# A change to a kernel

A Trainium2 kernel in Tile. Each change is traced through the code before it is run; then its result is given, and at the end why.

## The inputs

From the reference program:

~~~python
D_MODEL = 2048
BATCH = 1
SEQ = 128
DEPTH = 1
DEC_BATCH = 1
DEC_SEQ = 256
PAST_LEN = 128
GRID_W = 64
HEAD_DIM = 128
W_A = D_MODEL // 4
W_B = D_MODEL // 4
W_C = D_MODEL // 4
W_D = D_MODEL // 4
N_HEADS_A = W_A // HEAD_DIM
N_HEADS_B = W_B // HEAD_DIM
N_GROUPS_D = 4
GROUP_D = W_D // N_GROUPS_D
POOL_WINDOWS = (2, 4, 8, 16)
CHUNK_A = 64
CHUNK_B = 128
CONV_W = 3
D_FF = 5632
EPS = 1e-6
SPLIT_SIZES = (W_A,) * 5 + (W_B,) * 2 + (W_C,) * 3 + (W_D,)
D_IN = sum(SPLIT_SIZES)
SPLIT_POINTS = [int(v) for v in np.cumsum(SPLIT_SIZES)[:-1]]
kernel_name = 'hymba_style_diffusion_hgrn2_sgu_conv_pool_step'
_first_inputs = setup_inputs
_narrow_inputs = setup_inputs
~~~

The reference program's inputs, by name, type and shape:

~~~text
x_prompt: float32 [1, 128, 2048]
x_sample: float32 [1, 256, 2048]
c: float32 [1, 2048]
state_hgrn: float32 [1, 1, 2, 4, 128, 128]
c_ctx: float32 [2048]
w_ada: float32 [1, 2048, 12288]
b_ada: float32 [1, 12288]
norm_mix: float32 [1, 2048]
norm_ffn: float32 [1, 2048]
w_in: float32 [1, 2048, 5632]
lb_logits: float32 [1, 2, 512]
hgrn_norm: float32 [1, 512]
sgu_norm: float32 [1, 512]
w_sgu: float32 [1, 4, 128, 128]
b_sgu: float32 [1, 4, 128]
w_conv_c: float32 [1, 3, 512]
w_pool: float32 [1, 4, 128, 128]
pool_scale: float32 [1, 512]
w_out: float32 [1, 2048, 2048]
w_up: float32 [1, 2048, 11264]
w_conv_ffn: float32 [1, 3, 11264]
w_down: float32 [1, 5632, 2048]
norm_final: float32 [2048]
~~~

## The kernel

This version passes the check below.

~~~python
import numpy as np
import concourse.bass as bass
import concourse.tile as tile
from concourse import mybir
from concourse._compat import with_exitstack
F32 = mybir.dt.float32
F32R = mybir.dt.float32r
U8 = mybir.dt.uint8
AF = mybir.ActivationFunctionType
ALU = mybir.AluOpType
PSUM = bass.MemoryType.PSUM
P = 128
D = 2048
KD = D // P
T = 384
TP = 128
TS = 256
NG = 3
D_FF = 5632
GRID_W = 64
EPS = 1e-6
RANGES = ((0, TP, 0), (TP, T, 1))
WINDOWS = (2, 4, 8, 16)
LEVELS = (1, 2, 4, 8, 16, 32, 64)
PAD = 8
PW = PAD + TP + 2 * PAD + TS + PAD
OFF = (PAD, PAD + TP + 2 * PAD)
W_V, W_GBV, W_U, W_DX, W_CC, W_CH, W_CB, W_H0 = range(8)
N_WIN = 11
DUOS = ((W_V, W_GBV), (W_U, W_DX))
ROUNDS = ((0, 2), (2, 6), (6, 16))
ADA_PE = ((3, (0, 1)), (4, (0,)))
ADA_LAST = (4, (1,))
ADA_HELD = 8
ADA_DVE = ((2, (0, 1, 2, 3)), (5, (0, 1, 2, 3)))
START = ((), ((1,), (2,)), ((3, 4), (5, 6), (7,)))
WARM = (6, 8)
START_DVE = (3,)
RATE2 = 1.1
PARTS = ((0, 16), (16, 14), (30, 14))
SMALLS = (
    ("c", 32), ("norm_mix", 16), ("norm_ffn", 16), ("norm_final", 16), ("b_ada", 96),
    ("hgrn_norm", 4), ("sgu_norm", 4), ("pool_scale", 4), ("lb", 8),
    ("wcc", 12), ("wcf", 264),
)
T_DMA = 1.46
TABLES = (AF.Silu, AF.Sigmoid, AF.Gelu_apprx_tanh, AF.Exp, AF.Sqrt)
T_MM = 0.165
T_MM512 = 0.218
class Engine:
    def __init__(self, eng, pipe, key, fixed, slow, fast, quick):
        self._e, self._p, self._k = eng, pipe, key
        self._f, self._s, self._q, self._quick = fixed, slow, fast, quick
    table = None
    def __getattr__(self, name):
        f = getattr(self._e, name)
        if name == "dma_start":
            return f
        rate = self._q if name in self._quick else self._s
        def call(*args, **kw):
            out = kw["out"] if "out" in kw else args[0]
            n = 1
            for d in out.shape[1:]:
                n *= d
            cost = self._f + rate * n
            if name == "activation":
                cost += 0.09 * any(not isinstance(kw.get(x, 0.0), float) for x in ("scale", "bias"))
                func = kw.get("func", args[2])
                if func in TABLES and func != self.table:
                    self.table, cost = func, cost + 1.28
            self._p.book(self._k, cost)
            return f(*args, **kw)
        return call
class Pipe:
    def __init__(self, nc, pools, look_dma, look_split, backlog):
        self.nc = nc
        self.V = Engine(nc.vector, self, "d", 0.075, 1.04e-3, 0.52e-3, ("tensor_copy", "tensor_scalar"))
        self.S = Engine(nc.scalar, self, "a", 0.1, 0.83e-3, 0.83e-3, ())
        self.pools = pools
        self.LD, self.LS = look_dma, look_split
        self.backlog = backlog
        self.chunks = []
        self.threads = []
        self.now = 0.0
        self.clock = {"d": 0.0, "a": 0.0, "q": 12.0}
        self.end = 0.0
    def add(self, **chunk):
        self.chunks.append(dict(chunk, n=len(self.chunks)))
    def book(self, key, cost):
        self.clock[key] = max(self.clock[key], self.now) + cost
        self.end = max(self.end, self.clock[key])
    def dma(self, c):
        raw = self.pools[self.home(c)].tile([P, 1024], F32, tag="raw", name="raw")
        self.nc.sync.dma_start(raw, c["src"])
        c["raw"] = raw
        self.clock["q"] = max(self.clock["q"], self.now) + T_DMA
        c["there"] = self.clock["q"] + 2.0
    until = 0
    def home(self, c):
        if c.get("spare") is not None:
            return "spare"
        if "home" not in c:
            c["home"] = "pairs" if self.turn % 9 % 2 and c["n"] < self.until else "raw"
            self.turn += 1
        return c["home"]
    turn = 0
    def split(self, c):
        if not c.get("split", True):
            return 0
        def gen():
            c["hi"] = self.pools["hi"].tile([P, 1024], F32R, tag="hi", name="whi")
            c["lo"] = self.pools["lo"].tile([P, 1024], F32R, tag="lo", name="wlo")
            self.S.copy(c["hi"], c["raw"])
            yield
            self.V.tensor_sub(c["lo"], c["raw"], c["hi"].bitcast(F32))
        c["gen"] = gen()
        self.threads.insert(sum(t[0] in self.splits for t in self.threads), [c["gen"], c["there"]])
        self.splits.append(c["gen"])
        return 1
    splits = []
    hold = True
    def spawn(self, gen, delay=0.0):
        self.threads.append([gen, self.clock[delay] + 0.1 if isinstance(delay, str) else self.now + delay])
    def start(self, gen):
        self.spawn(gen)
        self.step(self.threads[-1])
    def step(self, th):
        self.end = self.now
        try:
            wait = next(th[0])
        except StopIteration:
            self.threads.remove(th)
            if th[0] in self.splits:
                self.splits.remove(th[0])
            return False
        th[1] = self.clock[wait] + 0.1 if isinstance(wait, str) else max(self.end, self.now) + (wait or 0.1)
        return True
    def run_threads(self):
        for th in list(self.threads):
            own = th[0] in self.splits
            if own and self.hold:
                continue
            while th in self.threads and th[1] <= self.now and (own or max(self.clock["d"], self.clock["a"]) - self.now < self.backlog):
                self.step(th)
    def finish(self, gen=None):
        while True:
            left = [th for th in self.threads if gen is None or th[0] is gen]
            if not left:
                return
            for th in left:
                while self.step(th):
                    pass
    def run(self):
        n = len(self.chunks)
        nxt, ahead, loaded = 0, 0, 0
        for c in sorted((c for c in self.chunks if "early" in c), key=lambda c: c["early"]):
            self.dma(c)
        for i in range(-1, n):
            while loaded < n:
                if "early" in self.chunks[loaded]:
                    loaded += 1
                    continue
                first = self.chunks[loaded].get("spare")
                if first is not None and i < first:
                    break
                if first is None:
                    home = self.home(self.chunks[loaded])
                    if sum(c.get("home") == home for c in self.chunks[i + 1:loaded]) >= self.LD[home]:
                        break
                self.dma(self.chunks[loaded])
                loaded += 1
            while nxt < loaded and ahead < self.LS + (i >= 0):
                ahead += self.split(self.chunks[nxt])
                nxt += 1
            if i < 0:
                continue
            c = self.chunks[i]
            ahead -= c.get("split", True)
            if c.get("pre"):
                c["pre"]()
            if self.now < c["there"]:
                self.now = c["there"]
                self.run_threads()
            if c.get("gen"):
                self.finish(c["gen"])
            for cost in c["mm"](c):
                self.now += cost
                self.run_threads()
            self.chunks[i] = c = {"spare": c.get("spare"), "home": c.get("home")}
@with_exitstack
def trunk(ctx, tc, a, o):
    nc = tc.nc
    const = ctx.enter_context(tc.tile_pool(name="const", bufs=1))
    wp = ctx.enter_context(tc.tile_pool(name="wp", bufs=1))
    sp = ctx.enter_context(tc.tile_pool(name="sp", bufs=20))
    hp = ctx.enter_context(tc.tile_pool(name="hp", bufs=1))
    tmp = ctx.enter_context(tc.tile_pool(name="tmp", bufs=2))
    psa = ctx.enter_context(tc.tile_pool(name="psa", bufs=5, space=PSUM))
    psm = ctx.enter_context(tc.tile_pool(name="psm", bufs=3, space=PSUM))
    class WPool:
        def __init__(self, bufs):
            self.bufs = bufs
        def tile(self, *args, **kw):
            return wp.tile(*args, bufs=self.bufs, **kw)
    class Spare:
        def tile(self, shape, dtype, tag, name):
            return sp.tile(shape, dtype, tag="s", name=name)
    class Pairs:
        def tile(self, shape, dtype, tag, name):
            return big(name)
    pipe = Pipe(nc, {"spare": Spare(), "pairs": Pairs(), "raw": WPool(5), "hi": WPool(3), "lo": WPool(3)}, {"raw": 5, "pairs": 4}, 2, 2.5)
    V, S, G, PE, SY = pipe.V, pipe.S, nc.gpsimd, nc.tensor, nc.sync
    def slot(name, dtype=F32, shape=(P, 4, T)):
        return sp.tile(list(shape), dtype, tag="s", name=name)
    def row_tile(name):
        return tmp.tile([P, T], F32, name=name, tag="t", bufs=3)
    def wide(name):
        return hp.tile([P, 512], F32, name=name, tag="v2", bufs=4)
    def pair(name):
        return big(name)[:, 0:2 * T].rearrange("p (i t) -> p i t", i=2)
    def big(name):
        return hp.tile([P, 1024], F32, name=name, tag="kq", bufs=4)
    def acc(name):
        return psa.tile([P, 512], F32, tag="acc", name=name)
    def misc(name):
        return psm.tile([P, 512], F32, tag="m", name=name)
    def pe(cost, out, *args, **kw):
        PE.matmul(out, *args, **kw)
        pipe.now += cost
    n_small = sum(n for _, n in SMALLS)
    x = [slot(f"x{i}") for i in range(4)]
    sm = const.tile([P, n_small], F32, name="sm")
    posr = const.tile([P, 32], F32, name="posr")
    pos = wide("pos")
    misc_c = const.tile([P, 2 * P], F32, name="misc_c")
    def load_x(i, t, q):
        q.dma_start(t, a["xT"][i * 512:(i + 1) * 512].rearrange("(k p) t -> p k t", p=P))
    load_x(0, x[0], SY)
    SY.dma_start(posr, a["pos_r"].rearrange("p k c -> p (k c)"))
    SY.dma_start(sm, a["smalls"])
    S.dma_start(misc_c, a["misc"])
    load_x(1, x[1], SY)
    S.dma_start(pos, a["pos_c"].rearrange("p k c -> p (k c)"))
    load_x(2, x[2], SY)
    load_x(3, x[3], SY)
    ident = misc_c[:, 0:P]
    ones = misc_c[:, P:2 * P]
    one1 = misc_c[:, P:P + 1]
    at, off = {}, 0
    for name, n in SMALLS:
        at[name] = sm[:, off:off + n]
        off += n
    cvec = at["c"].rearrange("p (k v) -> p k v", v=2)
    b_ada = at["b_ada"].rearrange("p (i k) -> p i k", k=KD)
    wcc = at["wcc"].rearrange("p (m w) -> p m w", w=3)
    wcf = at["wcf"].rearrange("p (m w) -> p m w", w=3)
    eps = const.tile([P, 1], F32, name="eps")
    G.memset(eps, EPS)
    warm = const.tile([P, 1], F32, name="warm")
    mhalf = const.tile([P, 4], F32, name="mhalf")
    G.memset(mhalf, -0.5)
    masks = const.tile([P, 8, P], U8, name="masks")
    mix = {}
    sqacc = const.tile([P, T], F32, name="sqacc")
    mods = const.tile([P, 6, KD, 2], F32, name="mods")
    def late_constants():
        lower_bounds()
        for i in range(2):
            m = wide("mload")
            G.dma_start(m, a["masks"][:, 512 * i:512 * (i + 1)])
            V.tensor_copy(masks[:, 4 * i:4 * i + 4].rearrange("p l t -> p (l t)"), m)
    def mixer_weights():
        t = slot("mixw", shape=(P, 12, P))
        mix["wsT"], mix["wpl"], mix["bsg"] = t[:, 0:4], t[:, 4:8], t[:, 8:12]
        G.dma_start(mix["wsT"], a["w_sguT"].rearrange("h s p -> s h p"))
        G.dma_start(mix["wpl"], a["w_pool"].rearrange("g i o -> i g o"))
        G.dma_start(mix["bsg"], a["b_sgu"].rearrange("(o n) -> o n", o=1).to_broadcast([P, 512]).rearrange("q (h p) -> q h p", h=4))
    def mixer_state():
        mix["st0"] = slot("st0", shape=(P, 8, P))
        G.dma_start(mix["st0"], a["state"].rearrange("d h k v -> k (d h) v"))
    lb8 = at["lb"]
    lbt = const.tile([P, 4, 8], F32, name="lbt")
    lb, omlb = lbt[:, 0], lbt[:, 1]
    def lower_bounds():
        V.tensor_max(lbt[:, 0], lb8, lb8)
        V.tensor_sub(lbt[:, 1], lb8, lbt[:, 0])
        S.activation(lbt[:, 2], lbt[:, 1], AF.Exp)
        V.reciprocal(lbt[:, 3], lbt[:, 2])
        V.tensor_mul(lbt[:, 2], lbt[:, 2], lbt[:, 3])
        V.tensor_sub(lb, lbt[:, 2], lbt[:, 2])
        V.tensor_scalar(out=omlb, in0=lb, scalar1=-1.0, scalar2=1.0, op0=ALU.mult, op1=ALU.add)
    pick = const.tile([P, 64], F32, name="pick")
    G.memset(pick, 0.0)
    G.memset(pick[:, 31:32], 1.0)
    svp = const.tile([P, 64], F32, name="svp")
    V.memset(svp, 0.0)
    sv = svp[:, 0:2 * KD].rearrange("p (k v) -> p k v", v=2)
    S.activation(sv, cvec, AF.Silu)
    S.activation(warm, eps, AF.Sqrt)
    def mean_square_rows(ps, sq):
        for g in range(NG):
            pe(0.21, ps[:, g:g + 1], sq[:, g * P:(g + 1) * P], one1, start=True, stop=True)
    def rstd_of(ps, n, count, name):
        r = tmp.tile([P, n], F32, name=f"{name}_r")
        V.tensor_scalar(out=r, in0=ps[:, 0:n], scalar1=1.0 / count, scalar2=EPS, op0=ALU.mult, op1=ALU.add)
        q = tmp.tile([P, n], F32, name=f"{name}_q")
        G.tensor_tensor(out=q, in0=r, in1=mhalf[:, 0:n], op=ALU.pow)
        return q
    def diags(q):
        out = []
        for g in range(NG):
            dg = tmp.tile([P, P], F32, name="dg", bufs=3)
            V.tensor_scalar(out=dg, in0=ident, scalar1=q[:, g:g + 1], scalar2=None, op0=ALU.mult)
            out.append(dg)
        return out
    def broadcast_rows(dst, dgs):
        for g in range(NG):
            pe(0.22, dst[:, g * P:(g + 1) * P], ones, dgs[g], start=True, stop=True)
    bc1 = tmp.tile([P, T], F32, name="bc1", bufs=1)
    def add_pos(xt, i, pos, posr):
        lat = xt[:, :, TP:T].rearrange("p k (r c) -> p k r c", c=GRID_W)
        if i < 2:
            add = posr[:, 16 * i:16 * i + 16].rearrange("p (k c) -> p k c", c=4).unsqueeze(3).to_broadcast([P, 4, 4, GRID_W])
        else:
            add = pos[:, 256 * (i - 2):256 * (i - 1)].rearrange("p (k c) -> p k c", c=GRID_W).unsqueeze(2).to_broadcast([P, 4, 4, GRID_W])
        for k in range(4):
            V.tensor_add(lat[:, k], lat[:, k], add[:, k])
    n1 = {}
    def input_squares(i):
        add_pos(x[i], i, pos, posr)
        n1[i] = slot("sq0")
        for k in range(0, 4, 2):
            S.activation(n1[i][:, k:k + 2], x[i][:, k:k + 2], AF.Square)
    def keep_warm(n):
        ps = misc("ps_warm")
        for _ in range(n):
            PE.matmul(ps[:, 0:2 * P], ident, misc_c, start=True, stop=True)
    def input_pairs(i):
        V.tensor_add(n1[i][:, 0:2], n1[i][:, 0:2], n1[i][:, 2:4])
    def input_sums(i):
        if i == 0:
            n1["ps"] = misc("ps_n1")
        for k in range(2):
            PE.matmul(n1["ps"][:, 0:T], ones, n1[i][:, k], start=i == 0 and k == 0, stop=i == 3 and k == 1)
    def input_norm():
        v1 = row_tile("v1")
        S.activation(v1, n1["ps"][:, 0:T], AF.Sqrt, bias=eps, scale=1.0 / D)
        V.reciprocal(bc1, v1)
    def columns(ps, n, place):
        tr = tmp.tile([P, 8, 32], F32, name="tr")
        V.transpose(tr[:, 0:n].rearrange("p j c -> p (j c)"), ps[:, 0:32 * n])
        j0 = 0
        for i, k0, m in place:
            dst = mods[:, i, k0:k0 + m]
            V.tensor_add(dst, tr[:, j0:j0 + m, 0:2], b_ada[:, i, k0:k0 + m].unsqueeze(2).to_broadcast([P, m, 2]))
            if i in (1, 4):
                nm = at["norm_mix" if i == 1 else "norm_ffn"][:, k0:k0 + m]
                V.scalar_tensor_tensor(out=dst, in0=dst, scalar=1.0, in1=nm.unsqueeze(2).to_broadcast([P, m, 2]), op0=ALU.add, op1=ALU.mult)
            j0 += m
    ada_ps = {}
    def ada_pe(src, key, k0, nk, place, then=None):
        w = 256 // nk
        def mm(c):
            if k0 == 0:
                ada_ps[key] = misc("ps_ada")
            ps = ada_ps[key]
            raw = c["raw"].rearrange("p (k s n) -> p k s n", k=nk, s=4)
            for k in range(k0, k0 + nk):
                for s in range(4):
                    PE.matmul(ps[32 * s:32 * s + 32, 0:w], svp[:, 2 * k:2 * k + 32], raw[:, k - k0, s], start=k == 0, stop=k == KD - 1, tile_position=(0, 32 * s))
                yield 0.07 + w * 0.00167
            if k0 + nk == KD:
                def later():
                    columns(ada_ps.pop(key), w // 32, place)
                    yield
                    if then:
                        then()
                pipe.spawn(later(), 0.2)
        return dict(src=src, mm=mm, split=False)
    def ada_mod_pe(i, halves=(0, 1)):
        return [ada_pe(a["w_ada_pe"][i - 2, h, k], (i, h), k, 1, [(i, 8 * h, 8)]) for h in halves for k in range(KD)]
    ada_acc, pending, ada_done = {}, [], {}
    def ada_dve(src, key, k2, place, then=None):
        def mm(c):
            raw = c["raw"].rearrange("p (k n) -> p k n", k=2)
            if k2 == 0:
                while len(pending) > 1:
                    pipe.finish(pending.pop(0))
                ada_acc[key] = [wide("aacc0"), wide("aacc1")]
            t = ada_acc[key]
            for kk in range(2):
                k = 2 * k2 + kk
                for v in range(2):
                    if k == 0:
                        V.tensor_scalar(out=t[v], in0=raw[:, kk], scalar1=sv[:, k, v:v + 1], scalar2=None, op0=ALU.mult)
                    else:
                        V.scalar_tensor_tensor(out=t[v], in0=raw[:, kk], scalar=sv[:, k, v:v + 1], in1=t[v], op0=ALU.mult, op1=ALU.add)
            if k2 == 7:
                def later():
                    ps = misc("ps_mod")
                    for v in range(2):
                        for s in range(4):
                            PE.matmul(ps[32 * s:32 * s + 32, 0:P], pick[:, 31 - v:63 - v], t[v][:, s * P:(s + 1) * P], start=v == 0, stop=v == 1, tile_position=(0, 32 * s))
                    pipe.now += 0.56
                    yield 0.4
                    columns(ps, 4, place)
                    yield
                    if then:
                        then()
                pending.append(later())
                ada_done[key] = pending[-1]
                pipe.spawn(pending[-1], "d")
            yield 0.0
        return dict(src=src, mm=mm, split=False)
    def ada_mod_dve(i, q4s):
        return [ada_dve(a["w_ada_dve"][i - 2, q4, k2], (i, q4), k2, [(i, 4 * q4, 4)]) for q4 in q4s for k2 in range(8)]
    def mm_a(out, wh, wl, xh, xl, first, last):
        PE.matmul(out, wh, xh, start=first, stop=False)
        PE.matmul(out, wh, xl, start=False, stop=False)
        PE.matmul(out, wl, xh, start=False, stop=last)
    def mm_b(out, xh, xl, wh, wl, first, last):
        PE.matmul(out, xh, wh, start=first, stop=False)
        PE.matmul(out, xh, wl, start=False, stop=False)
        PE.matmul(out, xl, wh, start=False, stop=last)
    def split_affine(src, hi, lo, A, B, bc):
        t = row_tile("ht")
        V.tensor_mul(t, src, bc)
        yield
        for t0, t1, v in RANGES:
            S.activation(t[:, t0:t1], t[:, t0:t1], AF.Identity, scale=A[:, v:v + 1], bias=B[:, v:v + 1])
        S.copy(hi, t)
        yield
        V.tensor_sub(lo, t, hi.bitcast(F32))
    hh, hl = [None] * 4, [None] * 4
    def h_slots(i, name):
        hh[i] = slot(f"{name}h{i}", F32R)
        hl[i] = slot(f"{name}l{i}", F32R)
    h_done, h_queue, h_workers = set(), [], []
    def h_worker():
        while h_queue:
            yield from h_make(h_queue.pop(0))
        h_workers.pop()
    def h_make(j):
        if j % 4 == 0:
            h_slots(j // 4, "h")
        parts = split_affine(x[j // 4][:, j % 4], hh[j // 4][:, j % 4], hl[j // 4][:, j % 4], mods[:, 1, j], mods[:, 0, j], bc1)
        if j == 0:
            yield next(parts)
            pipe.hold = False
            pipe.finish(pipe.splits[0])
        yield from parts
        h_done.add(j)
    z = {}
    yh, yl = [None] * 4, [None] * 4
    def y_slots(i):
        yh[i] = slot(f"yh{i}", F32R)
        yl[i] = slot(f"yl{i}", F32R)
    def need_h(n):
        while not all(k in h_done for k in range(n)):
            for th in list(pipe.threads):
                if th in pipe.threads and th[0] not in pipe.splits:
                    pipe.step(th)
    def win_shape(grp):
        return (NG, 512) if grp in (W_V, W_GBV) else (4, T)
    def win_product(grp, out, m, k, hi, lo, first, last):
        w = slice(m * P, (m + 1) * P)
        xh, xl = hh[k // 4][:, k % 4], hl[k // 4][:, k % 4]
        if grp in (W_V, W_GBV):
            mm_b(out, xh[:, w], xl[:, w], hi, lo, first, last)
            return 3 * T_MM512
        mm_a(out[:, 0:T], hi[:, w], lo[:, w], xh, xl, first, last)
        return 3 * T_MM
    def win_duo(i, k):
        def mm(c):
            need_h(k + 1)
            for n, grp in enumerate(DUOS[i]):
                n_acc, width = win_shape(grp)
                if k == 0:
                    z[grp] = slot(f"z{grp}", shape=(P, n_acc, width))
                for m in range(n_acc):
                    t = acc("acc0")
                    s = slice(512 * n, 512 * n + 512)
                    yield win_product(grp, t, m, k, c["hi"][:, s], c["lo"][:, s], True, True)
                    (ev_add if k else ev_first)(z[grp], m, t[:, 0:width])
        return dict(src=a["w_in_1"][i, k], mm=mm)
    def win_group(grp, rnd, evac):
        k_lo, k_hi = ROUNDS[rnd]
        n_acc, width = win_shape(grp)
        accs = []
        out = []
        for k0 in range(k_lo, k_hi, 2):
            def pre(k0=k0):
                if rnd < 2 or grp == 0:
                    need_h(k0 + 2)
                if rnd == 2 and k0 == k_lo:
                    if grp == 0:
                        mixer_weights()
                    if grp == W_CC:
                        late_constants()
                    if grp == W_H0:
                        mixer_state()
            def mm(c, k0=k0):
                if k0 == k_lo:
                    accs.extend(acc(f"acc{m}") for m in range(n_acc))
                    if rnd == 0:
                        z[grp] = slot(f"z{grp}", shape=(P, n_acc, width))
                hi = c["hi"].rearrange("p (k n) -> p k n", k=2)
                lo = c["lo"].rearrange("p (k n) -> p k n", k=2)
                for m in range(n_acc):
                    for kk in range(2):
                        yield win_product(grp, accs[m], m, k0 + kk, hi[:, kk], lo[:, kk], k0 + kk == k_lo, k0 + kk == k_hi - 1)
                    if k0 + 2 == k_hi:
                        evac(z[grp], m, accs[m][:, 0:width])
            out.append(dict(src=a["w_in"][grp, k0 // 2], mm=mm, pre=pre))
        return out
    def ev_first(zt, m, t):
        S.copy(zt[:, m], t)
    def ev_add(zt, m, t):
        V.tensor_add(zt[:, m], t, zt[:, m])
    def ev_gbv(zt, m, t):
        ev_add(zt, m, t)
        if m == NG - 1:
            pipe.spawn(sgu_norm(zt), "d")
    def sgu_norm(zt):
        ms = tmp.tile([P, 4], F32, name="ms")
        for g in range(NG):
            S.activation(zt[:, g], zt[:, g], AF.Gelu_apprx_tanh)
            yield False
        for g in range(NG):
            S.activation(wide("junk"), zt[:, g], AF.Square, accum_out=ms[:, g:g + 1])
            yield False
        yield "a"
        q = rstd_of(ms, NG, 512, "sg")
        yield 0.9
        for g in range(NG):
            S.activation(zt[:, g], zt[:, g], AF.Copy, scale=q[:, g:g + 1])
            yield False
    def ev_u(zt, m, t):
        ev_add(zt, m, t)
        if m == 3:
            pipe.spawn(sgu(zt), "d")
    def sgu(u):
        for h in range(4):
            S.activation(u[:, h], u[:, h], AF.Gelu_apprx_tanh)
            yield False
        gb = z.pop(W_GBV)
        for h in range(4):
            ps = misc("ps_sgu")
            for g in range(NG):
                pe(0.22, ps[:, g * P:(g + 1) * P], gb[:, g, h * P:(h + 1) * P], mix["wsT"][:, h], start=True, stop=True)
            yield
            t = row_tile("sgt").rearrange("p (g t) -> p g t", g=NG)
            V.scalar_tensor_tensor(out=t, in0=ps[:, 0:T].rearrange("p (g t) -> p g t", g=NG), scalar=at["sgu_norm"][:, h:h + 1],
                                   in1=mix["bsg"][:, h].unsqueeze(1).to_broadcast([P, NG, P]), op0=ALU.mult, op1=ALU.add)
            V.tensor_mul(u[:, h], t.rearrange("p g t -> p (g t)"), u[:, h])
            yield
    def ev_dx(zt, m, t):
        ev_add(zt, m, t)
        if m == 3:
            pipe.spawn(pool(z.pop(W_DX)), "d")
    def pool(d):
        inv = slot("inv")
        G.dma_start(inv.rearrange("p m t -> p (m t)"), a["invcnt"].rearrange("(o n) -> o n", o=1).to_broadcast([P, 4 * T]))
        yield 3.0
        y_slots(3)
        for m in range(4):
            w = WINDOWS[m]
            pad = wide("padx")
            G.memset(pad[:, 0:PW], 0.0)
            for (t0, t1, v) in RANGES:
                S.copy(pad[:, OFF[v]:OFF[v] + t1 - t0], d[:, m, t0:t1])
            yield
            cur, nxt, step = pad, wide("pads"), 1
            while step < w:
                n = PW - 2 * step + 1
                V.tensor_add(nxt[:, 0:n], cur[:, 0:n], cur[:, step:step + n])
                cur, nxt, step = nxt, cur, 2 * step
                yield
            for (t0, t1, v) in RANGES:
                s0 = OFF[v] - w // 2
                V.tensor_mul(nxt[:, t0:t1], cur[:, s0:s0 + t1 - t0], inv[:, m, t0:t1])
            V.tensor_sub(d[:, m], nxt[:, 0:T], d[:, m])
            yield
            ps = misc("ps_pool")
            pe(0.65, ps[:, 0:T], mix["wpl"][:, m], d[:, m], start=True, stop=True)
            sc = at["pool_scale"][:, m:m + 1]
            S.activation(yh[3][:, m], ps[:, 0:T], AF.Identity, scale=sc)
            yield
            V.scalar_tensor_tensor(out=yl[3][:, m], in0=ps[:, 0:T], scalar=sc, in1=yh[3][:, m].bitcast(F32), op0=ALU.mult, op1=ALU.subtract)
            yield
    def conv3(dst, src, w, m):
        for (t0, t1, v) in RANGES:
            V.scalar_tensor_tensor(out=dst[:, t0 + 1:t1], in0=src[:, t0:t1 - 1], scalar=w[:, m, 0:1], in1=dst[:, t0 + 1:t1], op0=ALU.mult, op1=ALU.add)
            V.scalar_tensor_tensor(out=dst[:, t0:t1 - 1], in0=src[:, t0 + 1:t1], scalar=w[:, m, 2:3], in1=dst[:, t0:t1 - 1], op0=ALU.mult, op1=ALU.add)
    def ev_ch(zt, m, t):
        ev_add(zt, m, t)
        V.tensor_mul(z[W_CC][:, m], z[W_CC][:, m], zt[:, m])
        S.activation(zt[:, m], z[W_CC][:, m], AF.Copy, scale=wcc[:, m, 1:2])
        if m == 3:
            pipe.spawn(conv(z[W_CC], zt), "a")
    def conv(cc, yc):
        for m in range(4):
            conv3(yc[:, m], cc[:, m], wcc, m)
            yield
        z.pop(W_CC)
    def ev_cb(zt, m, t):
        ev_add(zt, m, t)
        if m == 3:
            def mul():
                yc = z[W_CH]
                for m in range(4):
                    V.tensor_mul(yc[:, m], yc[:, m], zt[:, m])
                    yield
                z.pop(W_CB)
            pipe.spawn(mul(), "d")
    def ev_head(zt, m, t, hd):
        ev_add(zt, m, t)
        if m == 3:
            pipe.spawn(hgrn(zt, hd), "d")
    so = o["state"]
    def hgrn(zt, hd):
        z.pop(W_H0 + hd)
        vt, st0 = z[W_V], mix["st0"]
        Q, F, B = zt[:, 0], zt[:, 1], zt[:, 2]
        for d, y in enumerate((F, B)):
            S.activation(y, y, AF.Sigmoid)
        yield False
        for d, y in enumerate((F, B)):
            c = 4 * d + hd
            S.activation(y, y, AF.Identity, scale=omlb[:, c:c + 1], bias=lb[:, c:c + 1])
        S.activation(zt[:, 3], zt[:, 3], AF.Silu)
        yield
        wk = slot("hw")
        Vf, Vb, Uf, Ub = wk[:, 0], wk[:, 1], wk[:, 2], wk[:, 3]
        kq = pair("kq")
        KM, QM = kq[:, 0], kq[:, 1]
        S.activation(Vf, F, AF.Copy, scale=-1.0, bias=1.0)
        S.activation(Vb, B, AF.Copy, scale=-1.0, bias=1.0)
        V.tensor_mul(Uf, Q, F)
        V.tensor_mul(Ub, Q, B)
        yield
        V.tensor_add(KM, Vf, Vb)
        yield
        sc = Q.rearrange("p (g t) -> p g t", g=NG)
        def products(km, qm):
            ps = misc("ps_sc")
            for g in range(NG):
                s = slice(g * P, (g + 1) * P)
                pe(0.22, ps[:, s], km[:, s], qm[:, s], start=True, stop=True)
            return ps
        def merge(ps, lev):
            V.copy_predicated(sc, masks[:, lev].unsqueeze(1).to_broadcast([P, NG, P]), ps[:, 0:T].rearrange("p (g t) -> p g t", g=NG))
        def halves(ap, b):
            v = ap.rearrange("p (n two b) -> p n two b", two=2, b=b)
            return v[:, :, 0], v[:, :, 1]
        ps = products(KM, Q)
        yield
        merge(ps, 7)
        yield
        for lev, b in enumerate(LEVELS):
            n = T // (2 * b)
            (vf0, _), (_, vb1) = halves(Vf, b), halves(Vb, b)
            (_, uf1), (ub0, _) = halves(Uf, b), halves(Ub, b)
            (k0, k1), (q0, q1) = halves(KM, b), halves(QM, b)
            S.copy(k0, vf0)
            S.copy(k1, vb1)
            S.copy(q0, ub0)
            S.copy(q1, uf1)
            yield
            ps = products(KM, QM)
            (tf0, tf1), (tb0, tb1) = [[t[:, :, 0:1] for t in halves(y, b)] for y in (F, B)]
            V.tensor_mul(uf1, uf1, tf0.to_broadcast([P, n, b]))
            V.tensor_mul(vf0, vf0, tf1.to_broadcast([P, n, b]))
            V.tensor_mul(ub0, ub0, tb1.to_broadcast([P, n, b]))
            V.tensor_mul(vb1, vb1, tb0.to_broadcast([P, n, b]))
            V.tensor_mul(tf0, tf0, tf1)
            V.tensor_mul(tb0, tb0, tb1)
            yield
            merge(ps, lev)
            yield
        pt = misc("ps_vt")
        for i, (vv, g) in enumerate(((Vf, 0), (Vb, 0), (Vf, 1), (Vb, 2))):
            PE.transpose(pt[:, i * P:(i + 1) * P], vv[:, g * P:(g + 1) * P], ident)
        pipe.now += 0.8
        vT = wide("vT")
        S.copy(vT, pt)
        yield
        pS = misc("ps_st")
        for i, g in enumerate((0, 0, 1, 2)):
            pe(0.22, pS[:, i * P:(i + 1) * P], vT[:, i * P:(i + 1) * P], vt[:, g, hd * P:(hd + 1) * P], start=True, stop=True)
        sn = wide("sn")
        S.copy(sn[:, 0:2 * P], pS[:, 0:2 * P])
        G.dma_start(so[0:2, hd].rearrange("d k v -> k d v"), sn[:, 0:2 * P].rearrange("p (d v) -> p d v", d=2))
        yield
        for d, (tt, g) in enumerate(((F, 1), (B, 2))):
            V.scalar_tensor_tensor(out=sn[:, (2 + d) * P:(3 + d) * P], in0=st0[:, 4 * d + hd], scalar=tt[:, g * P:g * P + 1],
                                   in1=pS[:, (2 + d) * P:(3 + d) * P], op0=ALU.mult, op1=ALU.add)
        yield
        po = misc("ps_o")
        for g in range(NG):
            s = slice(g * P, (g + 1) * P)
            parts = [(vt[:, g, hd * P:(hd + 1) * P], sc[:, g])]
            if g == 1:
                parts += [(st0[:, hd], Uf[:, s]), (sn[:, 3 * P:4 * P], Ub[:, s])]
            if g == 2:
                parts += [(sn[:, 2 * P:3 * P], Uf[:, s]), (st0[:, 4 + hd], Ub[:, s])]
            for i, (l, r) in enumerate(parts):
                pe(0.22, po[:, s], l, r, start=i == 0, stop=i == len(parts) - 1)
        osb, o2 = KM, QM
        S.activation(o2, po[:, 0:T], AF.Square)
        S.copy(osb, po[:, 0:T])
        yield
        pm = misc("ps_ms")
        mean_square_rows(pm, o2)
        yield
        qn = rstd_of(pm, NG, P, "hg")
        yield 0.8
        dgs = diags(qn)
        yield
        pb = misc("ps_bc")
        broadcast_rows(pb, dgs)
        if yh[0] is None:
            y_slots(0)
        V.tensor_mul(osb, osb, zt[:, 3])
        yield
        V.scalar_tensor_tensor(out=osb, in0=osb, scalar=at["hgrn_norm"][:, hd:hd + 1], in1=pb[:, 0:T], op0=ALU.mult, op1=ALU.mult)
        yield
        S.copy(yh[0][:, hd], osb)
        yield
        V.tensor_sub(yl[0][:, hd], osb, yh[0][:, hd].bitcast(F32))
    def merge_streams(main, side, rate):
        due, side = 0.0, list(side)
        for c in main:
            pipe.add(**c)
            due += rate
            while side and due >= count(side[:1]):
                due -= count(side[:1])
                add_all(side.pop(0))
        return side
    def count(side):
        return sum(len(c) if isinstance(c, tuple) else 1 for c in side)
    def add_all(c):
        for b in c if isinstance(c, tuple) else (c,):
            pipe.add(**b)
    def pairs(cs):
        return [tuple(cs[i:i + 2]) for i in range(0, len(cs), 2)]
    def rounds(rnd, evac):
        if rnd:
            return [c for g in range(N_WIN) for c in win_group(g, rnd, evac)]
        out = [c for g in range(N_WIN) if g not in sum(DUOS, ()) for c in win_group(g, rnd, evac)]
        out.insert(1, win_duo(0, 1))
        out.insert(3, win_duo(1, 1))
        return out
    def make_h(js):
        h_queue.extend(js)
        for _ in range(min(2 - len(h_workers), len(js))):
            h_workers.append(1)
            pipe.spawn(h_worker())
    def ada_first(j):
        place = [(0, j, 1), (1, j, 1)]
        return [dict(ada_pe(a["w_ada_0"][j, k4], (0, -j), 4 * k4, 4, place, lambda: make_h((j,))), spare=-1) for k4 in range(4)]
    def ada_start(j2):
        def then():
            make_h((2 * j2, 2 * j2 + 1))
        place = [(0, 2 * j2, 2), (1, 2 * j2, 2)]
        if j2 in START_DVE:
            return [ada_dve(a["w_ada_1"][j2 - 1, k2], (0, j2), k2, place, then) for k2 in range(8)]
        return [ada_pe(a["w_ada_1"][j2 - 1, k2], (0, j2), 2 * k2, 2, place, then) for k2 in range(8)]
    def two_by_two(j2):
        cs = ada_start(j2)
        if j2 in START_DVE:
            return [cs[i:i + 2] for i in range(0, 8, 2)]
        return [[c] for c in pairs(cs)]
    for rnd, (k0, k1) in enumerate(ROUNDS):
        ada = [c for j2s in START[rnd] for cs in zip(*[two_by_two(j2) for j2 in j2s]) for b in cs for c in b]
        if rnd == 0:
            t0, t1, d0, d1 = ada_first(0), ada_first(1), win_duo(0, 0), win_duo(1, 0)
            for i, c in enumerate(t0 + [d0, t1[0], d1] + t1[1:]):
                c["early"] = i
            side = t0 + [d0] + t1 + [d1]
        else:
            main = rounds(rnd - 1, ev_first if rnd == 1 else ev_add)
            side = merge_streams(main, ada, count(ada) / (len(main) - 1.0))
        for c in side:
            add_all(c)
    evs = {W_V: ev_add, W_GBV: ev_gbv, W_U: ev_u, W_DX: ev_dx, W_CC: ev_add, W_CH: ev_ch, W_CB: ev_cb}
    last = []
    for g in range(N_WIN):
        if g == W_CB:
            before = len(last)
        last += win_group(g, 2, evs.get(g) or (lambda zt, m, t, hd=g - W_H0: ev_head(zt, m, t, hd)))
    side_dve = [c for i, q4s in ADA_DVE if i == 2 for c in ada_mod_dve(i, q4s)]
    side_pe = [c for i, hs in ADA_PE for c in ada_mod_pe(i, hs)]
    side_pe, held = side_pe[:-ADA_HELD], side_pe[-ADA_HELD:]
    mixed, side_pe = [], pairs(side_pe)
    while side_dve or side_pe:
        mixed += side_dve[:2] + side_pe[:1]
        side_dve, side_pe = side_dve[2:], side_pe[1:]
    mark = last[before]
    side2 = merge_streams(last, mixed, RATE2)
    pipe.until = next(i for i, c in enumerate(pipe.chunks) if c["mm"] is mark["mm"])
    x2, sq_left, FF = [None] * 4, [], {}
    def load_pos():
        P2["pos"] = wide("pos2")
        G.dma_start(P2["pos"], a["pos_c"].rearrange("p k c -> p (k c)"))
    P2 = {}
    def x_pos(i):
        add_pos(x2[i], i, P2["pos"], posr)
        yield
    def residual(t, m, gi):
        pipe.finish(ada_done[gi, m // 4])
        if gi == 2:
            pipe.finish(P2[m // 4])
        for t0, t1, v in RANGES:
            V.scalar_tensor_tensor(out=x2[m // 4][:, m % 4, t0:t1], in0=t[:, t0:t1], scalar=mods[:, gi, m, v:v + 1],
                                   in1=x2[m // 4][:, m % 4, t0:t1], op0=ALU.mult, op1=ALU.add)
    def squares(m):
        def gen():
            xt = x2[m // 4][:, m % 4]
            if m == 0:
                S.activation(sqacc, xt, AF.Square)
                return
            sq = row_tile("sq")
            S.activation(sq, xt, AF.Square)
            yield
            V.tensor_add(sqacc, sqacc, sq)
            sq_left.pop()
        if m:
            sq_left.append(m)
        pipe.spawn(gen(), "d")
    def split_y(i, src):
        y_slots(i)
        for m in range(4):
            S.copy(yh[i][:, m], src[:, m])
            yield
            V.tensor_sub(yl[i][:, m], src[:, m], yh[i][:, m].bitcast(F32))
    def wout_group(q4, ks, first, last):
        accs = []
        out = []
        for n, k0 in enumerate(ks):
            def pre(n=n):
                if first and q4 == 0:
                    if n == 0:
                        for i, src in ((2, W_CH), (1, W_U)):
                            P2["y", i] = split_y(i, z.pop(src))
                            pipe.spawn(P2["y", i])
                        load_pos()
                    if n in (2, 4):
                        pipe.finish(P2["y", 3 - n // 2])
                if first and n == 2:
                    x2[q4] = slot(f"xr{q4}")
                    load_x(q4, x2[q4], G)
                    P2[q4] = x_pos(q4)
                    pipe.spawn(P2[q4], 6.0)
                if last and q4 == 0 and n == 0:
                    pipe.finish()
                    z.pop(W_V)
            def mm(c, n=n, k0=k0):
                if n == 0:
                    accs.extend(acc(f"acc{m}") for m in range(4))
                hi = c["hi"].rearrange("p (k n) -> p k n", k=2)
                lo = c["lo"].rearrange("p (k n) -> p k n", k=2)
                for m in range(4):
                    w = slice(m * P, (m + 1) * P)
                    for kk in range(2):
                        k = k0 + kk
                        mm_a(accs[m][:, 0:T], hi[:, kk, w], lo[:, kk, w], yh[k // 4][:, k % 4], yl[k // 4][:, k % 4],
                             n == 0 and kk == 0, n == len(ks) - 1 and kk == 1)
                        yield 3 * T_MM
                    if n == len(ks) - 1:
                        residual(accs[m], 4 * q4 + m, 2)
                        if last:
                            squares(4 * q4 + m)
            out.append(dict(src=a["w_out"][q4, k0 // 2], mm=mm, pre=pre))
        return out
    main = [c for q4 in range(4) for c in wout_group(q4, (12, 14, 8, 10, 4, 6), True, False)]
    side2 = merge_streams(main, side2, count(side2) / 22.0)
    for c in side2:
        add_all(c)
    room = len(pipe.chunks)
    for q4 in range(4):
        for c in wout_group(q4, (0, 2), False, True):
            pipe.add(**c)
    last_mm = pipe.chunks[-1]["mm"]
    def then_norm(c):
        yield from last_mm(c)
        FF["norm"] = norm_h2()
        pipe.spawn(FF["norm"])
    pipe.chunks[-1]["mm"] = then_norm
    for c in held + ada_mod_pe(*ADA_LAST):
        pipe.add(**dict(c, spare=room))
    gh, gl = {}, {}
    def norm_rows():
        while sq_left:
            yield 0.3
        ps = misc("ps_n2")
        mean_square_rows(ps, sqacc)
        yield 0.3
        q = rstd_of(ps, NG, D, "n2")
        yield 0.9
        dgs = diags(q)
        yield
        bc = misc("ps_bc2")
        broadcast_rows(bc, dgs)
        yield 0.2
        S.copy(bc1, bc[:, 0:T])
        FF["bc"] = bc, bc1
    def norm_h2():
        h_done.clear()
        yield from norm_rows()
        bc_ps, bc = FF["bc"]
        def rest(k0):
            for k in range(k0, KD, 2):
                if hh2[k // 4] is None:
                    h_slots(k // 4, "h2")
                    hh2[k // 4] = True
                yield from split_affine(x2[k // 4][:, k % 4], hh[k // 4][:, k % 4], hl[k // 4][:, k % 4], mods[:, 4, k], mods[:, 3, k], bc_ps[:, 0:T] if k < 2 else bc)
                h_done.add(k)
        hh2 = [None] * 4
        for k0 in range(2):
            pipe.spawn(rest(k0))
    def g_slots(n):
        for i in range((n + 3) // 4):
            gh[i] = slot(f"gh{i}", F32R)
            gl[i] = slot(f"gl{i}", F32R)
    def up_group(part, i):
        b0, kb = PARTS[part][0] + 2 * i, 2 * i
        accs = []
        out = []
        for k2 in range(8):
            def pre(k2=k2):
                if k2 == 0 and i == 0:
                    if part == 0:
                        pipe.finish(FF["norm"])
                    g_slots(PARTS[part][1])
                if part == 0 and i == 0:
                    need_h(min(2 * k2 + 4, KD))
            def mm(c, k2=k2):
                if k2 == 0:
                    accs.extend([acc("acc0"), None, acc("acc2"), None])
                    accs[1], accs[3] = acc("acc1"), acc("acc3")
                hi = c["hi"].rearrange("p (k n) -> p k n", k=2)
                lo = c["lo"].rearrange("p (k n) -> p k n", k=2)
                for m in (0, 2, 1, 3):
                    w = slice(m * P, (m + 1) * P)
                    for kk in range(2):
                        k = 2 * k2 + kk
                        mm_a(accs[m][:, 0:T], hi[:, kk, w], lo[:, kk, w], hh[k // 4][:, k % 4], hl[k // 4][:, k % 4], k == 0, k == KD - 1)
                        yield 3 * T_MM
                    if k2 == 7 and m >= 2:
                        pipe.start(glu(accs[m - 2][:, 0:T], accs[m][:, 0:T], b0 + m - 2, kb + m - 2))
            out.append(dict(src=a["w_up"][b0 // 2, k2], mm=mm, pre=pre))
        return out
    def glu(av, ag, blk, kb):
        p, c = pair("glu"), pair("up")
        yv, yg, cv, cg = p[:, 0], p[:, 1], c[:, 0], c[:, 1]
        S.copy(cv, av)
        S.copy(cg, ag)
        S.activation(yg, cg, AF.Copy, scale=wcf[:, 44 + blk, 1:2])
        S.activation(yv, cv, AF.Copy, scale=wcf[:, blk, 1:2])
        yield
        conv3(yg, cg, wcf, 44 + blk)
        yield
        S.activation(yg, yg, AF.Silu)
        conv3(yv, cv, wcf, blk)
        yield
        V.tensor_mul(yv, yv, yg)
        yield
        S.copy(gh[kb // 4][:, kb % 4], yv)
        yield
        V.tensor_sub(gl[kb // 4][:, kb % 4], yv, gh[kb // 4][:, kb % 4].bitcast(F32))
        yield
    def down_group(part, q4):
        b0, n = PARTS[part]
        accs = []
        out = []
        for k2 in range(n // 2):
            def pre(k2=k2):
                if q4 == 0 and k2 == n // 2 - 1:
                    pipe.finish()
            def mm(c, k2=k2):
                if k2 == 0:
                    accs.extend(acc(f"acc{m}") for m in range(4))
                hi = c["hi"].rearrange("p (k n) -> p k n", k=2)
                lo = c["lo"].rearrange("p (k n) -> p k n", k=2)
                for m in range(4):
                    w = slice(m * P, (m + 1) * P)
                    for kk in range(2):
                        k = 2 * k2 + kk
                        mm_a(accs[m][:, 0:T], hi[:, kk, w], lo[:, kk, w], gh[k // 4][:, k % 4], gl[k // 4][:, k % 4], k == 0, k == n - 1)
                        yield 3 * T_MM
                    if k2 == n // 2 - 1:
                        residual(accs[m], 4 * q4 + m, 5)
                        if part == len(PARTS) - 1:
                            squares(4 * q4 + m)
            out.append(dict(src=a["w_down"][q4, b0 // 2 + k2], mm=mm, pre=pre))
        return out
    g2 = [c for i, q4s in ADA_DVE if i == 5 for c in ada_mod_dve(i, q4s)]
    for part, (b0, n) in enumerate(PARTS):
        ups = [c for i in range(n // 2) for c in up_group(part, i)]
        if part == 0:
            for c in ups[:8]:
                pipe.add(**c)
            ups = ups[8:]
        g2 = merge_streams(ups, g2, 0.6)
        for q4 in range(4):
            for c in down_group(part, q4):
                pipe.add(**c)
    keep_warm(WARM[0])
    for i in range(4):
        input_squares(i)
        if i:
            input_pairs(i - 1)
            input_sums(i - 1)
    input_pairs(3)
    input_sums(3)
    input_norm()
    pipe.chunks[4]["pre"] = lambda: (keep_warm(WARM[1]), need_h(1))
    pipe.run()
    pipe.finish()
    for _ in norm_rows():
        pass
    bc_ps, bc = FF["bc"]
    for m in range(KD):
        xt = x2[m // 4][:, m % 4]
        V.scalar_tensor_tensor(out=xt, in0=xt, scalar=at["norm_final"][:, m:m + 1], in1=bc_ps[:, 0:T] if m == 0 else bc, op0=ALU.mult, op1=ALU.mult)
        if m % 2 == 1:
            SY.dma_start(o["yT"][(m - 1) * P:(m + 1) * P].rearrange("(k p) t -> p k t", p=P), x2[m // 4][:, m % 4 - 1:m % 4 + 1])
def _constants():
    f32 = np.float32
    quarter = D // 4
    freq = np.exp(-np.log(f32(10000.0)) * np.arange(quarter, dtype=f32) / f32(quarter)).astype(f32)
    r = np.arange(TS // GRID_W, dtype=f32)[None, :] * freq[:, None]
    c = np.arange(GRID_W, dtype=f32)[None, :] * freq[:, None]
    pr = np.concatenate([np.sin(r), np.cos(r)], 0).astype(f32)
    pc = np.concatenate([np.sin(c), np.cos(c)], 0).astype(f32)
    s, t = np.arange(P)[:, None], np.arange(P)[None, :]
    masks = np.zeros((P, 8, P), f32)
    for i, b in enumerate(LEVELS):
        masks[:, i] = (s // (2 * b) == t // (2 * b)) & (s // b != t // b)
    masks[:, 7] = s == t
    inv = np.zeros((4, T), f32)
    for m, w in enumerate(WINDOWS):
        for t0, t1, _ in RANGES:
            n = t1 - t0
            pos = np.arange(n)
            cnt = np.clip(pos + w // 2, 0, n) - np.clip(pos - w // 2, 0, n)
            inv[m, t0:t1] = f32(1.0) / cnt.astype(f32)
    mi = np.zeros((P, 2 * P), f32)
    mi[:, 0:P] = np.eye(P)
    mi[:, P:2 * P] = 1.0
    def tiles(v):
        return np.ascontiguousarray(v.reshape(8, P, -1).transpose(1, 0, 2))
    return {"pos_r": tiles(pr), "pos_c": tiles(pc), "masks": masks.reshape(P, 8 * P), "invcnt": inv.reshape(-1), "misc": mi}
def _chunks(w, nk, cols):
    k = w.shape[0] // P
    out = []
    for cs in cols:
        g = np.concatenate([w[:, c0:c1] for c0, c1 in cs], 1)
        out.append(g.reshape(k // nk, nk, P, -1).transpose(0, 2, 1, 3).reshape(k // nk, P, -1))
    return np.stack(out)
def _weights(i):
    def cut(n, width, base=0):
        return [[(base + c, base + c + width)] for c in range(0, n, width)]
    def strips(nk, cols, tiles):
        c = _chunks(wa, nk, cols)
        return c.reshape(*c.shape[:3], nk, tiles, 4, 32).swapaxes(4, 5).reshape(c.shape)
    wa, wi, wo, wu, wd = (np.asarray(i[n])[0] for n in ("w_ada", "w_in", "w_out", "w_up", "w_down"))
    q, v, ff, fb, g, u, gbv, cb, cc, ch, dx = (512 * n for n in range(11))
    win = [[(c, c + 512)] for c in (v, gbv, u, dx, cc, ch, cb)]
    win += [[(c + h * P, c + (h + 1) * P) for c in (q, ff, fb, g)] for h in range(4)]
    up = [[(b, b + 256), (D_FF + b, D_FF + b + 256)] for b in range(0, D_FF, 256)]
    return {
        "w_ada_0": strips(4, [[(s * D + j, s * D + j + P) for s in range(2)] for j in (0, P)], 2),
        "w_ada_1": strips(2, [[(s * D + j, s * D + j + 256) for s in range(2)] for j in range(256, D, 256)], 4),
        "w_ada_pe": np.stack([strips(1, cut(D, 1024, m * D), 8) for m in range(2, 6)]),
        "w_ada_dve": np.stack([strips(2, cut(D, 512, m * D), 4) for m in range(2, 6)]),
        "w_in_1": _chunks(wi[:2 * P], 1, [win[g] + win[h] for g, h in DUOS]),
        "w_in": _chunks(wi, 2, win),
        "w_out": _chunks(wo, 2, cut(D, 512)),
        "w_up": _chunks(wu, 2, up),
        "w_down": _chunks(wd, 2, cut(D, 512)),
    }
def _layout(i):
    def col(v):
        v = np.asarray(v).reshape(-1)
        return v.reshape(-1, P).T
    xT = np.concatenate([np.asarray(i["x_prompt"])[0], np.asarray(i["x_sample"])[0]], 0).T
    cc = np.stack([np.asarray(i["c_ctx"]), np.asarray(i["c"])[0]], -1)
    parts = {
        "c": cc.reshape(KD, P, 2).transpose(1, 0, 2).reshape(P, 32),
        "norm_mix": col(i["norm_mix"]), "norm_ffn": col(i["norm_ffn"]), "norm_final": col(i["norm_final"]),
        "b_ada": col(i["b_ada"]), "hgrn_norm": col(i["hgrn_norm"]), "sgu_norm": col(i["sgu_norm"]),
        "pool_scale": col(i["pool_scale"]), "lb": col(i["lb_logits"]),
        "wcc": np.asarray(i["w_conv_c"])[0].reshape(3, 4, P).transpose(2, 1, 0).reshape(P, 12),
        "wcf": np.asarray(i["w_conv_ffn"])[0].reshape(3, 88, P).transpose(2, 1, 0).reshape(P, 264),
    }
    sm = np.concatenate([parts[n] for n, _ in SMALLS], 1)
    out = {
        "smalls": sm, "xT": xT,
        "state": np.asarray(i["state_hgrn"])[0, 0],
        "w_sguT": np.asarray(i["w_sgu"])[0].transpose(0, 2, 1),
        "b_sgu": np.asarray(i["b_sgu"]).reshape(-1),
        "w_pool": np.asarray(i["w_pool"])[0],
    }
    out.update(_weights(i))
    out.update(_constants())
    return {n: np.ascontiguousarray(v) for n, v in out.items()}
def kernel(**inputs):
    import concourse.bacc as bacc
    from concourse.bass_utils import run_bass_kernel_spmd
    nc = bacc.Bacc("TRN2", target_bir_lowering=False, num_devices=1)
    arrays = _layout(inputs)
    ins = {n: nc.dram_tensor(f"in_{n}", v.shape, mybir.dt.from_np(v.dtype), kind="ExternalInput").ap() for n, v in arrays.items()}
    outs = {
        "yT": nc.dram_tensor("out_yT", (D, T), F32, kind="ExternalOutput").ap(),
        "state": nc.dram_tensor("out_state", (2, 4, P, P), F32, kind="ExternalOutput").ap(),
    }
    with tile.TileContext(nc) as tc, tc.manual_schedule():
        trunk(tc, ins, outs)
    r = run_bass_kernel_spmd(nc, [{f"in_{n}": v for n, v in arrays.items()}], core_ids=[0])
    got = r.results[0]
    y = got["out_yT"].T
    st = got["out_state"]
    return (np.ascontiguousarray(y[:TP])[None], np.ascontiguousarray(y[TP:])[None], st.reshape(1, 1, 2, 4, P, P))
~~~

## The check

Each version is built for the chip and then run in the instruction-level simulator with its race detector on. The run must end, and the outputs must be finite and agree with the reference within bounds. A version can fail by a data race, a semaphore race, a deadlock, NaN or inf, wrong values, a read of memory that it has not written, or a refusal by the build. The simulator fills memory that was never written with NaN and refuses most reads of bytes that still belong to an earlier tile. Tile gives a tile its slot at its first write; tiles of one tag take their slots in the order in which the code first writes them, while other ready work may be reordered; a deadlock over slots is found when the kernel is built.

## Change 1, to the kernel above

~~~diff
--- before.py
+++ after.py
@@ -29,7 +29,7 @@
 N_WIN = 11
 DUOS = ((W_V, W_GBV), (W_U, W_DX))
 ROUNDS = ((0, 2), (2, 6), (6, 16))
-ADA_PE = ((3, (0, 1)), (4, (0,)))
+ADA_PE = ((3, (0,)), (4, (0,)), (3, (1,)))
 ADA_LAST = (4, (1,))
 ADA_HELD = 8
 ADA_DVE = ((2, (0, 1, 2, 3)), (5, (0, 1, 2, 3)))
@@ -357,7 +357,7 @@
                 nm = at["norm_mix" if i == 1 else "norm_ffn"][:, k0:k0 + m]
                 V.scalar_tensor_tensor(out=dst, in0=dst, scalar=1.0, in1=nm.unsqueeze(2).to_broadcast([P, m, 2]), op0=ALU.add, op1=ALU.mult)
             j0 += m
-    ada_ps = {}
+    ada_ps, ada_ready = {}, set()
     def ada_pe(src, key, k0, nk, place, then=None):
         w = 256 // nk
         def mm(c):
@@ -372,6 +372,7 @@
             if k0 + nk == KD:
                 def later():
                     columns(ada_ps.pop(key), w // 32, place)
+                    ada_ready.add(key)
                     yield
                     if then:
                         then()
@@ -887,7 +888,9 @@
         FF["norm"] = norm_h2()
         pipe.spawn(FF["norm"])
     pipe.chunks[-1]["mm"] = then_norm
-    for c in held + ada_mod_pe(*ADA_LAST):
+    for c in held:
+        pipe.add(**c)
+    for c in ada_mod_pe(*ADA_LAST):
         pipe.add(**dict(c, spare=room))
     gh, gl = {}, {}
     def norm_rows():
@@ -911,6 +914,8 @@
         bc_ps, bc = FF["bc"]
         def rest(k0):
             for k in range(k0, KD, 2):
+                while not {(3, k // 8), (4, k // 8)} <= ada_ready:
+                    yield 0.3
                 if hh2[k // 4] is None:
                     h_slots(k // 4, "h2")
                     hh2[k // 4] = True
~~~

### Trace

1. The diff, hunk by hunk.
- Hunk 1 reorders `ADA_PE` to keys (3,0), (4,0), (3,1). It touches the chunk order and which chunks become `held`.
- Hunk 2 adds the Python set `ada_ready`. No memory is involved.
- Hunk 3 adds `ada_ready.add(key)` after `columns(...)` in `later()` of `ada_pe`.
- Hunk 4 adds the `held` chunks without `spare=room`, so their raw tile moves from tag "s" to `home()`. `ADA_LAST` stays spare.
- Hunk 5 makes `rest` yield until keys (3,k//8) and (4,k//8) are in `ada_ready`. It touches the reads of `mods[:, 3]` and `mods[:, 4]`.

2. Hunk 1. Each key has 16 chunks, 48 in all. `side_pe[-8:]` was (4,0) k=8..15 and is now (3,1) k=8..15. The 40 side chunks are (3,0) k=0..15, (4,0) k=0..15 and (3,1) k=0..7. `pairs` cuts at even indices and keys change at 16 and 32, so no pair mixes keys. `mixed` still holds 32 DVE and 40 PE chunks, so `merge_streams` places the same kind of chunk at every position.

3. PSUM tag "m", 3 bufs. Can a slot be held longer than before? `ada_ps[key] = misc("ps_ada")` is taken at k0==0 and freed after `columns`. Keys run one after another, and the third key stays open across the last `wout_group` chunks until held k=15, exactly as (4,0) did. Tile lifetimes by position are unchanged. Each tile has its own bank, and `start=k == 0` opens each of the four quadrants once. The timeline estimate is 0.07 + 256·0.00167 ≈ 0.5 per chunk, the same for any key.

4. Sources. `a["w_ada_pe"][i - 2, h, k]` with i=3, h=1 is index [1,1,k] of a (4,2,16,128,1024) array, in range. `place` = [(3, 8, 8)] writes `mods[:, 3, 8:16]`. The scale branch `if i in (1, 4)` depends on i alone. Values do not depend on key order.

5. Hunk 4, home pool. For held chunks `c.get("spare")` is None. `c["n"] < self.until` is false, because `until` marks the W_CB group, well before `room`. Home is "raw": `wp`, tag "raw", bufs 5, shape [P, 1024] F32, as for all other raw tiles. No space grows, and tag "s" loses 8 tiles.

6. Can the raw prefetch deadlock? A load is issued at step i only if the raw chunks in `chunks[i + 1:loaded]` number under 5, before chunk i's `mm`. So chunk i plus up to 5 more are traced, 6 tiles on 5 bufs. The sixth DMA on SY waits for the release of chunk i's tile. Chunk i's readers need their own DMA, which is earlier on SY, and `svp` and the open `ps_ada` tile. For held chunk k the readers are four PE matmuls into a bank already held. None of them waits on a later SY instruction. While a later held DMA waits on a wout chunk's split, that split needs hi/lo slots freed by earlier PE matmuls. The cycle does not close.

7. Spare loads. (4,1) chunks carry `spare=room`, and they load once i ≥ room and `loaded` has passed the held chunks. With room=R, wout is R..R+7, held is R+8..R+15 and (4,1) is R+16..R+31. `loaded` reaches R+16 near i=R+10, once fewer than 5 raw chunks lie ahead, and then all 16 spare DMAs are issued. Before the change, 24 spare tiles were issued near i=R+2. Now 16 are issued after all wout matmuls that free `yh`/`yl`. Live "s" tiles are x2 (4), up to 16 spare, and h2 slots arriving two at a time, on 20 bufs.

8. Can an h2 slot wait on a spare release that waits back? `h_slots(0)` may be traced after the spare DMAs. It would wait for spare tile R+16, which is released by PE matmuls of (4,1). Those need a "m" slot among ps_ada (3,1), `ps_n2` and `ps_bc2`. `ps_n2` is freed by `rstd_of`, which is traced earlier. `ps_ada` (3,1) is freed by `columns` on V, which could sit behind a blocked `tensor_sub(lo, ...)`. Three slots remain: (3,1), `ps_bc2` and the freed `ps_n2` slot, which (4,1) takes in rotation. Its matmuls can proceed, so releases follow.

9. Hunk 5, written before read. For k=0..7, keys (3,0) and (4,0) finish in the side stream before `room`, so they are ready. For k=8..15, both (3,1) and (4,1) are needed. `ada_ready.add(key)` follows the traced `columns` writes, so the reads in `split_affine` come later in program order and Tile orders them. The guard closes the stale-`mods` suspicion.

10. Can the guard spin for ever at trace time? `need_h` steps every non-split thread, including the pending `later()` of (4,1), which was spawned at R+31 before the first up chunk. `pipe.finish(FF["norm"])` steps only `norm_h2`, which spawns `rest` and ends. No full `pipe.finish()` lies between R+7 and R+32. Keys match as `(i, h)`, and start keys (0,·) do not collide.

11. Weighing. No race, unwritten read or value change was found. The riskiest new access is the read of `mods[:, 3, 8:16]`, now written late, and it is closed by `while not {(3, k // 8), (4, k // 8)} <= ada_ready`. The remaining risk is a slot cycle in tag "s" or "m", which steps 7 and 8 do not close into a loop. The version should pass.

Verdict before the run: it passes the check (chance of passing: 85 in 100).

### Result

The version passed the check.

## Why change 1 passed

A near version read memory that it had not written, or went out of bounds:

~~~text
RuntimeError: Attempt to read data for sbuf tensor mods_101 (id: 19) accessed memory that's uninitialized
~~~

From that version to this one:

~~~diff
--- before.py
+++ after.py
@@ -30,5 +30,5 @@
 DUOS = ((W_V, W_GBV), (W_U, W_DX))
 ROUNDS = ((0, 2), (2, 6), (6, 16))
-ADA_PE = ((3, (0, 1)), (4, (0,)))
+ADA_PE = ((3, (0,)), (4, (0,)), (3, (1,)))
 ADA_LAST = (4, (1,))
 ADA_HELD = 8
@@ -358,5 +358,5 @@
                 V.scalar_tensor_tensor(out=dst, in0=dst, scalar=1.0, in1=nm.unsqueeze(2).to_broadcast([P, m, 2]), op0=ALU.add, op1=ALU.mult)
             j0 += m
-    ada_ps = {}
+    ada_ps, ada_ready = {}, set()
     def ada_pe(src, key, k0, nk, place, then=None):
         w = 256 // nk
@@ -373,4 +373,5 @@
                 def later():
                     columns(ada_ps.pop(key), w // 32, place)
+                    ada_ready.add(key)
                     yield
                     if then:
@@ -914,4 +915,6 @@
         def rest(k0):
             for k in range(k0, KD, 2):
+                while not {(3, k // 8), (4, k // 8)} <= ada_ready:
+                    yield 0.3
                 if hh2[k // 4] is None:
                     h_slots(k // 4, "h2")
~~~

The weak place is `rest`, where `split_affine` reads `mods[:, 4, k]` and `mods[:, 3, k]`. Two rules meet here: Tile orders a read only after writes traced before it, and `Pipe` traces threads by its modelled clock.

Without `spare=room`, the last held chunk and all 16 `ADA_LAST` loads are issued at chunk room+10, where the original issued them at room+2. By hand (not run, assuming no DMA backlog), the last held chunk is `there` 3·1.46+2 ≈ 6.4 after `then_norm` spawns the norm, and the last (4,1) chunk 19·1.46+2 ≈ 29.7 after. In the original the held chunks finish at about 8·0.5 = 4, and the last (4,1) chunk is `there` at 25·1.46+2−6·3.96 ≈ 14.7. Only this timing protected the original.

The near version has the late loads, the old `ADA_PE` with (4,0) held, and no guard. A read of `mods` was traced before `columns` wrote it, which fits "accessed memory that's uninitialized". The message names no slice: likely `mods[:, 4, 0:8]`, otherwise `mods[:, 4, 8:16]`.

The line that keeps this version right is `while not {(3, k // 8), (4, k // 8)} <= ada_ready`, with `ada_ready.add(key)` placed after `columns`. The new `ADA_PE` finishes (4,0) before `room`, so k=0..7 never wait.

On a chip. No chip run of this version is shown, and a pass in the simulator leaves that open.

The trace in hindsight. Step 9 decided it: the guard puts the reads of `mods` after the traced `columns` writes. The counts hold on recount (40 side chunks, 6 raw tiles on 5 bufs, loads at R+10 against R+2). Step 7 found the later loads but did not link them to the later write of `mods[:, 4, 8:16]`, and step 11 named only `mods[:, 3, 8:16]` as the riskiest read, though the same guard covers both. Step 8 rested on a guess about the allocator ("takes in rotation"). The build and run settle the slot doubts of steps 6 to 8 on tags "raw", "s" and "m".

To carry over. When a change delays the chunks that produce a value in a kernel whose trace order follows a modelled clock, check each reader of that value for an explicit guard that traces it after the write, since a read traced first gets no dependency on the write.
